# A change to a kernel

A Trainium2 kernel in raw Bass. Each change is traced through the code before it is run; then its result is given, and at the end why.

## The inputs

From the reference program:

~~~python
D_MODEL = 2048
BATCH = 1
SEQ = 256
DEPTH = 2
GRID_W = 64
CTX_LEN = 256
N_MIXERS = 2
N_SSD = (DEPTH + 1) // 2
N_MLA = DEPTH // 2
SSD_EXPAND = 2
D_INNER = SSD_EXPAND * D_MODEL
SSD_HEAD_DIM = 64
SSD_HEADS = D_INNER // SSD_HEAD_DIM
SSD_GROUPS = 8
SSD_STATE = 128
SSD_CONV = 5
SSD_CHUNK = 128
SSD_GN = SSD_GROUPS * SSD_STATE
CONV_CH = D_INNER + 2 * SSD_GN
SSD_IN = 2 * D_INNER + 2 * SSD_GN + 2 * SSD_HEADS
DT_MIN = 1e-3
DT_MAX = 1e-1
MLA_HEADS = 16
Q_RANK = 512
KV_RANK = 512
QK_NOPE = 128
QK_ROPE = 64
V_DIM = 128
MLA_GATE = MLA_HEADS * V_DIM
MLA_IN = Q_RANK + KV_RANK + QK_ROPE + MLA_GATE
ATTN_BLOCK = 128
ROPE_BASE = 10000.0
ALPHA = (2 * DEPTH) ** 0.25
BETA = (8 * DEPTH) ** -0.25
LN_EPS = 1e-5
RMS_EPS = 1e-6
kernel_name = 'hybrid_ssd_mla_deepnorm_prefix'
_drawn_inputs = setup_inputs
def setup_inputs(seed: int = 0) -> dict:
    key = jax.random.key(seed)
    ks = iter(jax.random.split(key, 40))
    def nrm(shape, scale):
        return jax.random.normal(next(ks), shape, jnp.float32) * scale
    def unif(shape, lo, hi):
        return jax.random.uniform(next(ks), shape, jnp.float32, lo, hi)
    dt0 = jnp.exp(unif((N_SSD, 2, SSD_HEADS), math.log(DT_MIN), math.log(DT_MAX)))
    return {
        'x': nrm((BATCH, SEQ, D_MODEL), 1.0),
        'c': nrm((BATCH, D_MODEL), 1.0),
        'ctx': nrm((BATCH, CTX_LEN, D_MODEL), 1.0),
        'c_ctx': nrm((D_MODEL,), 1.0),
        'ada_w': nrm((DEPTH, D_MODEL, 3 * D_MODEL), D_MODEL ** -0.5),
        'ada_b': nrm((DEPTH, 3 * D_MODEL), 0.02),
        'ln_g': 1.0 + nrm((DEPTH, D_MODEL), 0.05),
        'ln_b': nrm((DEPTH, D_MODEL), 0.02),
        'ssd_w_in': nrm((N_SSD, D_MODEL, SSD_IN), D_MODEL ** -0.5),
        'ssd_conv_w': nrm((N_SSD, SSD_CONV, CONV_CH), SSD_CONV ** -0.5),
        'ssd_conv_b': nrm((N_SSD, CONV_CH), 0.02),
        'ssd_dt_bias': dt0 + jnp.log(-jnp.expm1(-dt0)),
        'ssd_a_log': jnp.log(unif((N_SSD, 2, SSD_HEADS), 1.0, 16.0)),
        'ssd_d': 1.0 + nrm((N_SSD, SSD_HEADS), 0.1),
        'ssd_norm_w': 1.0 + nrm((N_SSD, D_INNER), 0.05),
        'ssd_w_out': nrm((N_SSD, D_INNER, D_MODEL), BETA * D_INNER ** -0.5),
        'mla_w_in': nrm((N_MLA, D_MODEL, MLA_IN), D_MODEL ** -0.5),
        'mla_q_norm': 1.0 + nrm((N_MLA, Q_RANK), 0.05),
        'mla_kv_norm': 1.0 + nrm((N_MLA, KV_RANK), 0.05),
        'mla_w_uq': nrm((N_MLA, Q_RANK, MLA_HEADS * (QK_NOPE + QK_ROPE)), Q_RANK ** -0.5),
        'mla_w_ukv': nrm((N_MLA, KV_RANK, MLA_HEADS * (QK_NOPE + V_DIM)), KV_RANK ** -0.5),
        'mla_w_o': nrm((N_MLA, MLA_GATE, D_MODEL), BETA * MLA_GATE ** -0.5),
    }
def setup_inputs(seed=0):
    import zlib
    import numpy as np
    out = dict(_drawn_inputs(seed))
    spreads = {}
    factors = {'ctx': 3.468,
     'ada_b': 5.238,
     'ssd_conv_b': 8.0,
     'ssd_d': 8.0,
     'ssd_norm_w': 5.28,
     'mla_q_norm': 8.0,
     'mla_kv_norm': 8.0}
    for name, (base, spread) in spreads.items():
        noise = np.random.default_rng([zlib.crc32(name.encode()), seed]).standard_normal(out[name].shape)
        drawn = base * np.exp(spread * noise) if base else spread * noise
        out[name] = __import__('jax').numpy.asarray(drawn.astype(out[name].dtype))
    for name, factor in factors.items():
        out[name] = (out[name] * factor).astype(out[name].dtype)
    return out
~~~

## The kernel

This version passes the check below. Parts that the changes do not touch are left out, as marked.

~~~python
from contextlib import ExitStack
import numpy as np
import concourse.bass as bass
from concourse import mybir
F32 = mybir.dt.float32
F32R = mybir.dt.float32r
ALU = mybir.AluOpType
ACT = mybir.ActivationFunctionType
AX = mybir.AxisListType
P = 128
D = 2048
KT = D // P
T = 512
TC = 256
NC = T // P
GROUPS = 8
GT = 4
HG = 8
HD = 64
TAPS = 5
RING = 4
UNIT = 1024
RANK = 512
HEADS = 16
SCALE = (128 + 64) ** -0.5
ALPHA = 4 ** 0.25
LN_EPS = 1e-5
RMS_EPS = 1e-6
DT_UNITS = 2
PROJ_UNITS = 20
WOUT_AT = DT_UNITS + GROUPS * PROJ_UNITS
WOUT_UNITS = 16
MLA_AT = WOUT_AT + 4 * WOUT_UNITS
GATE_UNITS = 32
LATENT_UNITS = 18
HEAD_AT = MLA_AT + GATE_UNITS + LATENT_UNITS
HEAD_UNITS = 7
WO_AT = HEAD_AT + 4 * HEAD_UNITS
WO_UNITS = 8
UNITS = WO_AT + 4 * WO_UNITS
SPLIT_AHEAD = 3
# ... lines 42 to 45 left out
ADAL = 64
ADA_K = D // GROUPS
ADA_UNITS = 16
ADA_DOTS = 8
CONV_AT = 0
NORM_AT = CONV_AT + GROUPS * 36
ADA0_AT = NORM_AT + 32
ADAL_AT = ADA0_AT + 32
LNG_AT = ADAL_AT + 64
LNB_AT = LNG_AT + 16
QN_AT = LNB_AT + 16
KVN_AT = QN_AT + 4
COND_AT = KVN_AT + 4
PARS = COND_AT + 32
DT_ROW, WST_ROW, ECS_ROW, ETOT_ROW, A_ROW, D_ROW = 0, 8, 16, 24, 32, 40
TAB_ROWS = 41
LINKS_PER_GROUP = 60
STEPS = [(0, 0), (0, 1), (0, 2), (0, 3), (1, 1), (1, 0), (1, 3), (1, 2)]
DIAG = [0, 1, 3, 2]
READS_STATE = [n for n in range(8) if n not in (0, 4)]
MAKES_STATE = [n for n in range(8) if n not in (3, 7)]
SUM_BANK = [3, 6]
X_BANK = [6, 7, 4, 5]
class Step:
    def __init__(self, eng, sem):
        self.eng, self.sem, self.base, self.n = eng, sem, 0, 0
    def link(self, ins):
        self.n += 1
        ins.then_inc(self.sem, 1)
        self.eng.wait_ge(self.sem, self.base + self.n)
    def enter(self, i, start, per):
        self.base, self.n = i * per + start, 0
    def leave(self, turns, start, per):
        assert self.n == per, f"{self.n} links in a turn"
        self.base, self.n = start + turns * per, 0
def program(nc, hbm):
    with ExitStack() as ctx:
        def sem(name):
            return ctx.enter_context(nc.semaphore(name))
        place = [-(-nc.sbuf_base // 32) * 32]
        def sb(name, shape, dtype=F32):
            t = nc.alloc_sbuf_tensor_at(name, [P] + shape, dtype, offset=place[0])
            place[0] += int(np.prod(shape)) * 4
            place[0] = -(-place[0] // 32) * 32
            assert place[0] <= nc.sbuf_usable_end, (name, place[0])
            return t
# ... lines 92 to 108 left out
        region_l = place[0]
# ... lines 110 to 113 left out
        place[0] = region_l
        ada = sb("ada", [2, 4, ADA_K])
        condg = sb("condg", [2, ADA_K])
        part = sb("part", [ADAL, 2])
        sz = sb("sz", [NC, T])
        pad = sb("pad", [2, 2, TC + TAPS - 1])
        xbc = sb("xbc", [6, T])
        ccur = sb("ccur", [T])
        xtok = sb("xtok", [NC, T])
        y_t = xtok
        btok = sb("btok", [NC, P])
# ... lines 125 to 136 left out
        normg = sb("normg", [4])
        place[0] = region_u
        y_all = sb("y_all", [2 * KT, T])
        place[0] = region_l
        r_c = sb("r_c", [2, D])
        r_x = sb("r_x", [2, D])
        yr_hi = sb("yr_hi", [2, 2, T], F32R)
        yr_lo = sb("yr_lo", [2, 2, T], F32R)
        region_rows = place[0]
        gate0 = sb("gate0", [2, D])
        wtmp = sb("wtmp", [2, T])
        place[0] = region_rows
# ... lines 149 to 151 left out
        place[0] = region_l
        sq = sb("sq", [2, T])
        rsd = sb("rsd", [2, T])
        gate1 = sb("gate1", [D])
        place[0] = region_l + 2 * D * 4 * 2
        gates = sb("gates", [HEADS, TC])
        cq = sb("cq", [4, TC])
        ckv = sb("ckv", [4, T])
        cq_hi = sb("cq_hi", [4, TC], F32R)
        cq_lo = sb("cq_lo", [4, TC], F32R)
        ckv_hi = sb("ckv_hi", [4, T], F32R)
        ckv_lo = sb("ckv_lo", [4, T], F32R)
        kr = sb("kr", [T])
        trig = sb("trig", [2, TC])
        rot = sb("rot", [P])
        place[0] = region_u
# ... lines 168 to 177 left out
        place[0] = region_h
        rows1 = sb("rows1", [2, D])
        ps = ctx.enter_context(nc.psum_tensor("ps", [P, 8, T], F32))
# ... lines 181 to 186 left out
        hi_ready, lo_ready, w_used = sem("hi_ready"), sem("lo_ready"), sem("w_used")
        ada0_pe, ada0_dve, ada_used = sem("ada0_pe"), sem("ada0_dve"), sem("ada_used")
        condg_loaded, condg_ready, am_ready = sem("condg_loaded"), sem("condg_ready"), sem("am_ready")
# ... lines 190 to 197 left out
        pads_clear, tile_full, tile_evac, pad_ready = (
            sem("pads_clear"), sem("tile_full"), sem("tile_evac"), sem("pad_ready"))
        conv_done, silu_done = sem("conv_done"), sem("silu_done")
        xt_full, xtok_ready, bt_full, btok_ready = (
            sem("xt_full"), sem("xtok_ready"), sem("bt_full"), sem("btok_ready"))
        cb_full, cbs_ready, slice_ready = sem("cb_full"), sem("cbs_ready"), sem("slice_ready")
# ... lines 204 to 209 left out
            sem("gated"), sem("sq_done"), sem("var_ready"), sem("root_ready"), sem("y_normed"))
        ada_taken = sem("ada_taken")
        yt_full, yt_evac, y_spilled = sem("yt_full"), sem("yt_evac"), sem("y_spilled")
        y_loaded, res_loaded = sem("y_loaded"), sem("res_loaded")
        g0_full, g0_taken, g0_taken_act = sem("g0_full"), sem("g0_taken"), sem("g0_taken_act")
        yhi_ready, ylo_ready, wo_full, wo_taken = (
            sem("yhi_ready"), sem("ylo_ready"), sem("wo_full"), sem("wo_taken"))
# ... lines 217 to 239 left out
        block = ctx.enter_context(nc.Block())
        @block.sync
        def _(sp):
            def load_unit(s, slot, first=False):
                if not first:
                    sp.wait_ge(lo_ready, s - RING + 1)
                sp.dma_start(raw[:, slot, :], hbm["stream"][s]).then_inc(raw_loaded[slot], 16)
# ... lines 247 to 270 left out
            def load_ada(g, n):
                for u in (2 * n, 2 * n + 1):
                    if u >= 2:
                        sp.wait_ge(ada_used, g * ADA_UNITS * ADA_DOTS + (u - 1) * ADA_DOTS)
                    elif not isinstance(g, int) or g > 0:
                        sp.wait_ge(ada_used, g * ADA_UNITS * ADA_DOTS + (u - 1) * ADA_DOTS)
                    sp.dma_start(ada[:, u % 2], hbm["ada"][g * ADA_UNITS + u]).then_inc(ada_loaded[u % 2], 16)
            def load_group(g, proj):
                for j in range(PROJ_UNITS):
                    if proj:
                        load_unit(DT_UNITS + PROJ_UNITS * (g + 1) + j, (DT_UNITS + j) % RING)
                    if j == 6:
                        if not isinstance(g, int) or g > 0:
                            sp.wait_ge(ada_used, g * ADA_UNITS * ADA_DOTS)
                        sp.dma_start(condg[:], hbm["cond_groups"][g].to_broadcast([P, 2, ADA_K])).then_inc(
                            condg_loaded, 16)
                    if j % 2 == 0 and j >= 8:
                        load_ada(g, j // 2 - 4)
                load_ada(g, 6)
                load_ada(g, 7)
            load_group(0, True)
            with sp.Fori(1, GROUPS - 1) as i:
                load_group(i, True)
            for s in range(WOUT_AT, WOUT_AT + RING):
                load_unit(s, s % RING)
            load_group(GROUPS - 1, False)
            sp.wait_ge(w_used, WOUT_AT)
            for g in range(GROUPS):
                if g >= GROUPS - 1:
                    sp.wait_ge(y_spilled, 16 * GROUPS)
                elif g == 0:
                    sp.wait_ge(y_spilled, 16 * (GROUPS - 1))
                sp.dma_start(y_all[:, g * GT:g * GT + GT, :], hbm["y"][g]).then_inc(y_loaded, 16)
            sp.wait_ge(y_normed, GROUPS)
            sp.wait_ge(ada_taken, GROUPS)
            for n, rows in enumerate((r_c, r_x)):
                sp.dma_start(rows[:], hbm["x_tm"][2 * n:2 * n + 2].rearrange("c p n -> p c n")).then_inc(
                    res_loaded, 16)
            with sp.Fori(0, 2) as i:
                for b in range(2):
                    for u in range(WOUT_UNITS):
                        k = b * WOUT_UNITS + u + RING
                        load_unit(WOUT_AT + k + i * 2 * WOUT_UNITS, (WOUT_AT + k) % RING)
            sp.wait_ge(wo_taken, NC * 6)
            for n in range(2):
                sp.dma_start(rows0[:, n, :], hbm["ln_rows"][0, n].to_broadcast([P, D])).then_inc(rows0_loaded, 16)
            sp.dma_start(trig[:], hbm["trig"]).then_inc(trig_loaded, 16)
            sp.dma_start(rot[:], hbm["consts"][2]).then_inc(rot_loaded, 16)
            with sp.Fori(0, (UNITS - MLA_AT - RING) // RING - 1) as i:
                for q in range(RING):
# ... lines 321 to 331 left out
        def _(pool):
            def low(s, slot):
                pool.wait_ge(hi_ready, s + 1)
                nc.gpsimd.tensor_tensor(w_lo[:, slot], raw[:, slot], w_hi[:, slot].bitcast(F32),
                                        ALU.subtract).then_inc(lo_ready, 1)
            ahead = DT_UNITS + PROJ_UNITS + SPLIT_AHEAD
            for s in range(ahead):
                low(s, s % RING)
            def group(g, proj):
                for j in range(PROJ_UNITS):
                    if proj:
                        low(g * PROJ_UNITS + (ahead + j), (ahead + j) % RING)
                    h, odd = divmod(j, 2)
                    if odd and h < 8:
                        c = DIAG[h // 2]
                        pool.wait_ge(slice_ready, g + 1)
                        pool.wait_ge(seg_full, g * 8 + h)
                        for n, a in enumerate((a_hi, a_lo)):
                            for d in range(2):
                                heads = a[:, 2 * c + d, h % 2 * 4:h % 2 * 4 + 4].bitcast(F32)
                                ins = nc.gpsimd.tensor_tensor(
                                    am[:, n, d], tri[:, d].bitcast(F32).unsqueeze(1).to_broadcast([P, 4, P]),
                                    heads.unsqueeze(2).to_broadcast([P, 4, P]), ALU.mult)
                        ins.then_inc(am_ready, 1)
            pool.wait_ge(consts_ready, 1)
            group(0, True)
            with pool.Fori(1, GROUPS - 1) as i:
                group(i, True)
            group(GROUPS - 1, False)
            at = ahead + PROJ_UNITS * (GROUPS - 1)
            with pool.Fori(0, (UNITS - at) // RING) as i:
                for q in range(RING):
                    low(i * RING + (at + q), (at + q) % RING)
# ... lines 365 to 367 left out
        def _(act):
            step = Step(act, act_step)
            def split_high(s, slot, turn=None, first=False):
                act.wait_ge(raw_loaded[slot], 16 * turn)
                if not first:
                    act.wait_ge(w_used, s - RING + 1)
                nc.scalar.activation(w_hi[:, slot], raw[:, slot], ACT.Copy).then_inc(hi_ready, 1)
# ... lines 375 to 404 left out
            def silu_tiles(g):
                for t in range(6):
                    act.wait_ge(conv_done, 6 * g + t + 1)
                    nc.scalar.activation(xbc[:, t], xbc[:, t], ACT.Silu).then_inc(silu_done, 1)
            def silu_z(g):
                for c in range(NC):
                    act.wait_ge(w_used, DT_UNITS + PROJ_UNITS * (g + 1))
                    nc.scalar.activation(sz[:, c], ps[:, c], ACT.Silu).then_inc(tile_evac, 1)
# ... lines 413 to 420 left out
                    nc.scalar.activation(xw[:], xw[:], ACT.Exp).then_inc(cs_exp, 1)
            silu_tiles(0)
            silu_z(0)
            def group(g, proj):
                for j in range(PROJ_UNITS):
                    if proj:
                        s = DT_UNITS + PROJ_UNITS + j + SPLIT_AHEAD
                        act.wait_ge(raw_loaded[s % RING], 16 * (s // RING + 1) + g * 16 * (PROJ_UNITS // RING))
                        act.wait_ge(w_used, g * PROJ_UNITS + (s - RING + 1))
                        nc.scalar.activation(w_hi[:, s % RING], raw[:, s % RING], ACT.Copy).then_inc(hi_ready, 1)
                        if j % 2 == 0 and 2 <= j < 14:
                            evac_tile(g + 1, j // 2 - 1)
                    if j == 1:
                        for c in range(NC):
                            act.wait_ge(xt_full, NC * g + c + 1)
                            act.wait_ge(y_spilled, 16 * g)
                            act.wait_ge(gated, NC * g)
                            nc.scalar.activation(xtok[:, c], ps[:, X_BANK[c]], ACT.Copy).then_inc(xtok_ready, 1)
                    if j == 2:
                        act.wait_ge(bt_full, g + 1)
                        act.wait_ge(st_full, 6 * g)
                        nc.scalar.activation(btok[:].rearrange("p c n -> p (c n)"), ps[:, 6], ACT.Copy).then_inc(btok_ready, 1)
                    if j == 3:
                        act.wait_ge(condg_loaded, 16 * g + 16)
                        nc.scalar.activation(condg[:], condg[:], ACT.Silu).then_inc(condg_ready, 1)
                    if j % 2 == 0 and 2 <= j < 18:
                        h = j // 2 - 1
                        act.wait_ge(seg_full, 8 * g + h + 1)
                        act.wait_ge(yd_full, 8 * g + max(h - 1, 0))
                        nc.scalar.activation(em[:, h % 2].rearrange("p a n -> p (a n)"), ps[:, 4 + h % 2],
                                             ACT.Exp).then_inc(decay_ready, 1)
                    if j in (13, 15, 17, 19):
                        m = (j - 13) // 2
                        c = STEPS[4 + m][1]
                        act.wait_ge(gated, NC * g + m + 1)
                        nc.scalar.activation(sz[:, c], y[:, c], ACT.Square,
                                             accum_out=stat[:, c:c + 1]).then_inc(sq_done, 1)
                act.wait_ge(var_ready, g + 1)
                nc.scalar.activation(stat[:, 8:12], stat[:, 4:8], ACT.Sqrt).then_inc(root_ready, 1)
                if proj:
                    silu_tiles(g + 1)
                    silu_z(g + 1)
                for k in range(GT):
                    act.wait_ge(yt_full, GT * g + k + 1)
                    nc.scalar.activation(y_t[:, k], ps[:, 4 + k], ACT.Copy,
                                         scale=normg[:, k:k + 1]).then_inc(yt_evac, 1)
                act.wait_ge(yt_evac, GT * g + GT)
                act.dma_start(hbm["y"][g], y_t[:]).then_inc(y_spilled, 16)
            group(0, True)
            with act.Fori(1, GROUPS - 1) as i:
                group(i, True)
            group(GROUPS - 1, False)
            act.wait_ge(y_spilled, 16 * GROUPS)
            for b in range(4):
                act.wait_ge(g0_full, b + 1)
                nc.scalar.activation(gate0[:, 0, b * T:b * T + T], ps[:, b], ACT.Copy).then_inc(g0_taken_act, 1)
            def y_high(q_next, kt, slot):
                nc.scalar.activation(yr_hi[:, slot], y_all[:, kt:kt + 2], ACT.Copy).then_inc(yhi_ready, 1)
            act.wait_ge(y_loaded, 16 * GROUPS)
            y_high(0, 0, 0)
            with act.Fori(0, 2) as i:
                for b in range(2):
                    for u in range(WOUT_UNITS):
                        s = WOUT_AT + b * WOUT_UNITS + u + SPLIT_AHEAD
                        split_high(i * 2 * WOUT_UNITS + s, s % RING, turn=i * (2 * WOUT_UNITS // RING) + (s // RING + 1))
                        y_high(None, 2 * ((u + 1) % WOUT_UNITS), (u + 1) % 2)
            act.wait_ge(lnvar_ready, 1)
            nc.scalar.activation(stat[:, 20:24], stat[:, 16:20], ACT.Sqrt).then_inc(lnroot_ready, 1)
            for k in range(KT):
                act.wait_ge(utmp_ready, KT + k + 1)
                nc.scalar.activation(u_hi[:, k], utmp1[:, k % 2], ACT.Copy).then_inc(uhi_ready, 1)
            with act.Fori(0, 4) as i:
                for t in range(4):
# ... lines 494 to 568 left out
        def _(dve):
# ... lines 570 to 650 left out
            def conv_weights(g_next):
                if isinstance(g_next, int):
                    src = par[:, CONV_AT + 36 * g_next:CONV_AT + 36 * g_next + 36]
                else:
                    src = par[:, bass.ds(g_next * 36 + CONV_AT, 36)]
                link(vec.tensor_copy(convg[:], src))
            def conv(g, t):
                out = xbc[:, t].rearrange("p (s n) -> p s n", s=2)
                dve.wait_ge(tile_evac, 10 * g + t + 1)
                if not (isinstance(g, int) and g == 0):
                    dve.wait_ge(xt_full, NC * g)
                    dve.wait_ge(bt_full, g)
                    dve.wait_ge(cb_full, g)
                link(vec.tensor_scalar(out, pad[:, t % 2, :, 0:TC], convg[:, 5 * t:5 * t + 1],
                                       convg[:, 30 + t:31 + t], ALU.mult, ALU.add))
                for j in range(1, TAPS):
                    ins = vec.scalar_tensor_tensor(out=out, in0=pad[:, t % 2, :, j:j + TC],
                                                   scalar=convg[:, 5 * t + j:5 * t + j + 1], in1=out,
                                                   op0=ALU.mult, op1=ALU.add)
                    if j < TAPS - 1:
                        link(ins)
                ins.then_inc(conv_done, 1)
            conv_weights(0)
            for t in range(6):
                conv(0, t)
            def group(g, proj):
                if isinstance(g, int):
                    src = tab[:, :, g * HG:g * HG + HG]
                    nsrc = par[:, NORM_AT + GT * g:NORM_AT + GT * g + GT]
# ... lines 680 to 706 left out
                def weighed(h):
                    c = DIAG[h // 2]
                    row = lambda d, a: gt[:, DT_ROW + 2 * c + d, h % 2 * 4 + a:h % 2 * 4 + a + 1]
                    for a in range(4):
                        ins = vec.tensor_scalar(tmp[:, a * P:a * P + P], cbs[:, 0, c], row(0, a), None, ALU.mult)
                    link(ins)
                    for a in range(4):
                        ins = vec.scalar_tensor_tensor(out=tmp[:, a * P:a * P + P], in0=cbs[:, 1, c], scalar=row(1, a),
                                                       in1=tmp[:, a * P:a * P + P], op0=ALU.mult, op1=ALU.add)
                    link(ins)
                    dve.wait_ge(decay_ready, 8 * g + h + 1)
                    vec.tensor_tensor(em[:, h % 2], em[:, h % 2], tmp[:].rearrange("p (a n) -> p a n", a=4),
                                      ALU.mult).then_inc(m_ready, 1)
                def ada_share(n):
                    if n == 0:
                        dve.wait_ge(condg_ready, g + 1)
                    dve.wait_ge(m_ready, 8 * g + n + 1)
                    for u in (2 * n, 2 * n + 1):
                        dve.wait_ge(ada_loaded[u % 2], g * 16 * (ADA_UNITS // 2) + 16 * (u // 2 + 1))
                        for t in range(4):
                            for s in range(2):
                                m = u * ADA_DOTS + 2 * t + s
                                if m >= 2:
                                    dve.wait_ge(ada_used, g * ADA_UNITS * ADA_DOTS + (m - 1))
                                vec.scalar_tensor_tensor(
                                    out=tmp[:, s * ADA_K:s * ADA_K + ADA_K], in0=ada[:, u % 2, t], scalar=1.0, in1=condg[:, s],
                                    op0=ALU.mult, op1=ALU.mult, accum_out=part[:, 4 * u + t, s:s + 1]).then_inc(ada_used, 1)
                    dve.wait_ge(ada_used, g * ADA_UNITS * ADA_DOTS + (2 * n + 2) * ADA_DOTS)
                dve.wait_ge(xtok_ready, NC * g + NC)
                dve.wait_ge(cbs_ready, g + 1)
                state_x(0)
                for n in range(8):
                    d, c = STEPS[n]
                    weighed(n)
                    if n in READS_STATE:
                        dve.wait_ge(yo_full, 6 * g + READS_STATE.index(n) + 1)
                        dve.wait_ge(m_ready, 8 * g + n + 1)
                        vec.tensor_tensor(heads(tmp[:]), heads(ps[:, 7]), per_head(ECS_ROW + 2 * c + d),
# ... lines 745 to 760 left out
                    if n % 2 == 1:
                        own = DIAG[n // 2]
                        dve.wait_ge(yd_full, 8 * g + n + 1)
                        vec.tensor_tensor(y[:, own], y[:, own], ps[:, 6], ALU.add).then_inc(yd_taken, 1)
                        dve.wait_ge(yd_taken, 4 * g + n // 2 + 1)
                    if d == 1:
                        dve.wait_ge(tile_evac, 10 * g + 7 + c)
                        vec.tensor_tensor(y[:, c], y[:, c], sz[:, c], ALU.mult).then_inc(gated, 1)
                    if proj and 1 <= n < 7:
                        conv(g + 1, n - 1)
                    if n < 7:
                        ada_share(n)
                dve.wait_ge(sq_done, NC * g + NC)
# ... lines 774 to 786 left out
                group(i, True)
            step.leave(GROUPS - 2, start, LINKS_PER_GROUP)
            group(GROUPS - 1, False)
            dve.wait_ge(y_spilled, 16 * GROUPS)
            for b in range(4):
                dve.wait_ge(g0_full, 4 + b + 1)
                vec.tensor_copy(gate0[:, 1, b * T:b * T + T], ps[:, 4 + b]).then_inc(g0_taken, 1)
            dve.wait_ge(g0_taken, 4)
            dve.wait_ge(g0_taken_act, 4)
            vec.memset(wtmp[:, 0], 0.0).then_inc(wo_taken, 2 * NC)
            def y_low(q_next, kt, slot):
                dve.wait_ge(yhi_ready, q_next)
                vec.tensor_tensor(yr_lo[:, slot], y_all[:, kt:kt + 2], yr_hi[:, slot].bitcast(F32),
                                  ALU.subtract).then_inc(ylo_ready, 1)
            y_low(1, 0, 0)
            start = step.base + step.n
            with dve.Fori(0, 2) as i:
                step.enter(i, start, 2 * NC)
                for b in range(2):
                    for u in range(WOUT_UNITS):
                        y_low(i * 2 * WOUT_UNITS + (b * WOUT_UNITS + u + 2), 2 * ((u + 1) % WOUT_UNITS), (u + 1) % 2)
                    dve.wait_ge(res_loaded, 32)
                    for c in range(NC):
                        col = bass.ds(i * 2 * T + b * T, T)
                        dve.wait_ge(w_used, i * 2 * WOUT_UNITS + (WOUT_AT + (b + 1) * WOUT_UNITS))
                        link(vec.tensor_tensor(wtmp[:, c % 2], ps[:, 4 * b + c], gate0[:, c // 2, col], ALU.mult))
                        rows = (r_c if c < 2 else r_x)[:, c % 2, col]
                        vec.scalar_tensor_tensor(out=rows, in0=rows, scalar=ALPHA, in1=wtmp[:, c % 2],
                                                 op0=ALU.mult, op1=ALU.add).then_inc(wo_taken, 1)
            step.leave(2, start, 2 * NC)
            def normalise(rows, n, var_sem, root_sem, at):
                for c in range(n):
                    for q in range(4):
                        ins = vec.bn_stats(bn[:, c, 6 * q:6 * q + 6], rows[c][:, q * T:q * T + T])
                    link(ins)
                    link(vec.bn_aggr(stat[:, 48 + 2 * c:50 + 2 * c], bn[:, c]))
                    ins = vec.tensor_scalar(stat[:, at + c:at + c + 1], stat[:, 49 + 2 * c:50 + 2 * c], LN_EPS, None, ALU.add)
                ins.then_inc(var_sem, 1)
                dve.wait_ge(root_sem, 1)
                link(vec.reciprocal(stat[:, 56:56 + n], stat[:, at + 4:at + 4 + n]))
            dve.wait_ge(wo_taken, NC * 6)
            rows = [r_c[:, 0], r_c[:, 1], r_x[:, 0], r_x[:, 1]]
            normalise(rows, 4, lnvar_ready, lnroot_ready, 16)
            for c in range(4):
# ... lines 831 to 947 left out
        def _(pe):
            mm = nc.tensor.matmul
            def product(out, lhs, rhs, first, last):
                mm(out, lhs[0], rhs[0], start=first, stop=False)
                mm(out, lhs[0], rhs[1], start=False, stop=False)
                return mm(out, lhs[1], rhs[0], start=False, stop=last)
            def weights(slot, cols):
                view = lambda w: w[:, slot].rearrange("p (k n) -> p k n", n=cols)
                return view(w_hi), view(w_lo)
# ... lines 957 to 974 left out
            def project(g, j):
                pe.wait_ge(lo_ready, PROJ_UNITS * g + (DT_UNITS + j + 1))
                slot = (DT_UNITS + j) % RING
                if j < 12:
                    t, half = divmod(j, 2)
                    w = weights(slot, P)
                    if half == 0:
                        if isinstance(g, int) and g == 0 and t < 4:
                            pe.wait_ge(dt_abs, 1)
                        else:
                            pe.wait_ge(tile_evac, 10 * g + max(t - 3, 0))
                    for k in range(8):
                        kt = half * 8 + k
                        ins = product(ps[:, t % 4], (w[0][:, k], w[1][:, k]), (u_hi[:, kt], u_lo[:, kt]),
                                      kt == 0, kt == KT - 1)
                else:
                    u = j - 12
                    w = weights(slot, T)
                    if u == 0:
                        pe.wait_ge(tile_evac, 10 * g + 6)
                    for c in range(NC):
                        for k in range(2):
                            kt = 2 * u + k
                            cols = slice(c * P, c * P + P)
                            ins = product(ps[:, c], (u_hi[:, kt, cols], u_lo[:, kt, cols]),
                                          (w[0][:, k], w[1][:, k]), kt == 0, kt == KT - 1)
                ins.then_inc(w_used, 1)
# ... lines 1002 to 1064 left out
                        ins = mm(ps[:, 6, hd * HD:hd * HD + HD], em[:, n % 2, a], xtok[:, c, hd * HD:hd * HD + HD],
                                 start=True, stop=True)
                    ins.then_inc(yd_full, 1)
            def group(g, proj):
                for j in range(PROJ_UNITS):
                    scan(g, j)
                    if proj:
                        project(g + 1, j)
                pe.wait_ge(y_normed, g + 1)
                pe.wait_ge(yd_taken, 4 * g + 4)
                for k in range(GT):
                    for c in range(NC):
                        ins = nc.tensor.transpose(ps[:, 4 + k, c * P:c * P + P], y[:, c, k * P:k * P + P], ident[:])
                    ins.then_inc(yt_full, 1)
# ... lines 1079 to 1082 left out
            group(GROUPS - 1, False)
            pe.wait_ge(ada_taken, GROUPS)
            pe.wait_ge(yt_evac, GT * GROUPS)
            pe.wait_ge(tile_evac, 10 * GROUPS)
            for s in range(2):
                for t in range(KT):
                    ins = mm(ps[:, 4 * s + t // 4, t % 4 * P:t % 4 * P + P],
                             modl[:, t, s:s + 1].to_broadcast([P, P]), ident[:], start=True, stop=True)
                    if t % 4 == 3:
                        ins.then_inc(g0_full, 1)
            with pe.Fori(0, 2) as i:
                for b in range(2):
                    pe.wait_ge(wo_taken, i * 2 * NC + (b + 1) * NC)
                    for u in range(WOUT_UNITS):
                        at = b * WOUT_UNITS + u
                        pe.wait_ge(ylo_ready, i * 2 * WOUT_UNITS + (at + 1))
                        pe.wait_ge(lo_ready, i * 2 * WOUT_UNITS + (WOUT_AT + at + 1))
                        w = weights((WOUT_AT + at) % RING, T)
                        for c in range(NC):
                            cols = slice(c * P, c * P + P)
                            for k in range(2):
                                ins = product(ps[:, 4 * b + c], (yr_hi[:, u % 2, k, cols], yr_lo[:, u % 2, k, cols]),
                                              (w[0][:, k], w[1][:, k]), u == 0 and k == 0,
                                              u == WOUT_UNITS - 1 and k == 1)
                        ins.then_inc(w_used, 1)
            pe.wait_ge(ln_ready, 4)
            for k in range(KT):
                if k >= 4:
# ... lines 1111 to 1274 left out
    def a(name):
        return np.asarray(inp[name])
# ... lines 1277 to 1287 left out
    kr = m_in[:, 1024:1088]
# ... lines 1289 to 1307 left out
    def tiles(vec):
        return vec.reshape(-1, P).T
# ... lines 1310 to 1312 left out
        cols = np.concatenate([np.arange(g * T, (g + 1) * T), inner + np.arange(g * P, (g + 1) * P),
                               inner + 1024 + np.arange(g * P, (g + 1) * P)])
# ... lines 1315 to 1331 left out
def kernel(**inputs):
# ... lines 1333 to 1336 left out
    hbm = {k[3:]: nc.dram_tensor(k, v.shape, F32, kind="ExternalInput").ap() for k, v in arrays.items()}
    hbm["y"] = nc.dram_tensor("inner_rows", (GROUPS, P, GT, T), F32, kind="Internal").ap()
    hbm["out"] = nc.dram_tensor("out", (1, TC, D), F32, kind="ExternalOutput").ap()
# ... lines 1340 to 1343 left out
~~~

## The check

Each version is built for the chip and then run in the instruction-level simulator with its race detector on. The run must end, and the outputs must be finite and agree with the reference within bounds. A version can fail by a data race, a semaphore race, a deadlock, NaN or inf, wrong values, a read of memory that it has not written, or a refusal by the build. The simulator fills memory that was never written with NaN and refuses most reads of bytes that still belong to an earlier tile.

## Change 1, to the kernel above

~~~diff
--- before.py
+++ after.py
@@ -30,6 +30,8 @@
 PROJ_UNITS = 20
 WOUT_AT = DT_UNITS + GROUPS * PROJ_UNITS
 WOUT_UNITS = 16
+EARLY = WOUT_UNITS - 2
+EARLY_FROM = 4
 MLA_AT = WOUT_AT + 4 * WOUT_UNITS
 GATE_UNITS = 32
 LATENT_UNITS = 18
@@ -116,8 +118,10 @@
         condg = sb("condg", [2, ADA_K])
         part = sb("part", [ADAL, 2])
         sz = sb("sz", [NC, T])
+        region_y = place[0]
         pad = sb("pad", [2, 2, TC + TAPS - 1])
         xbc = sb("xbc", [6, T])
+        after_xbc = place[0]
         ccur = sb("ccur", [T])
         xtok = sb("xtok", [NC, T])
         y_t = xtok
@@ -139,9 +143,11 @@
         y_all = sb("y_all", [2 * KT, T])
         place[0] = region_l
         r_c = sb("r_c", [2, D])
-        r_x = sb("r_x", [2, D])
+        place[0] = region_y
         yr_hi = sb("yr_hi", [2, 2, T], F32R)
         yr_lo = sb("yr_lo", [2, 2, T], F32R)
+        assert place[0] <= after_xbc
+        r_x = sb("r_x", [2, D])
         region_rows = place[0]
         gate0 = sb("gate0", [2, D])
         wtmp = sb("wtmp", [2, T])
@@ -153,15 +159,16 @@
         sq = sb("sq", [2, T])
         rsd = sb("rsd", [2, T])
         gate1 = sb("gate1", [D])
-        place[0] = region_l + 2 * D * 4 * 2
         gates = sb("gates", [HEADS, TC])
+        kr = sb("kr", [T])
+        assert place[0] <= region_y + 16384
+        place[0] = region_rows
         cq = sb("cq", [4, TC])
         ckv = sb("ckv", [4, T])
         cq_hi = sb("cq_hi", [4, TC], F32R)
         cq_lo = sb("cq_lo", [4, TC], F32R)
         ckv_hi = sb("ckv_hi", [4, T], F32R)
         ckv_lo = sb("ckv_lo", [4, T], F32R)
-        kr = sb("kr", [T])
         trig = sb("trig", [2, TC])
         rot = sb("rot", [P])
         place[0] = region_u
@@ -210,7 +217,7 @@
             sem("gated"), sem("sq_done"), sem("var_ready"), sem("root_ready"), sem("y_normed"))
         ada_taken = sem("ada_taken")
         yt_full, yt_evac, y_spilled = sem("yt_full"), sem("yt_evac"), sem("y_spilled")
-        y_loaded, res_loaded = sem("y_loaded"), sem("res_loaded")
+        y_loaded, res_loaded = [sem(f"y_loaded{g}") for g in range(GROUPS - 1)], sem("res_loaded")
         g0_full, g0_taken, g0_taken_act = sem("g0_full"), sem("g0_taken"), sem("g0_taken_act")
         yhi_ready, ylo_ready, wo_full, wo_taken = (
             sem("yhi_ready"), sem("ylo_ready"), sem("wo_full"), sem("wo_taken"))
@@ -275,43 +282,47 @@
                     elif not isinstance(g, int) or g > 0:
                         sp.wait_ge(ada_used, g * ADA_UNITS * ADA_DOTS + (u - 1) * ADA_DOTS)
                     sp.dma_start(ada[:, u % 2], hbm["ada"][g * ADA_UNITS + u]).then_inc(ada_loaded[u % 2], 16)
-            def load_group(g, proj):
+            def load_cond(g):
+                if not isinstance(g, int) or g > 0:
+                    sp.wait_ge(ada_used, g * ADA_UNITS * ADA_DOTS)
+                sp.dma_start(condg[:], hbm["cond_groups"][g].to_broadcast([P, 2, ADA_K])).then_inc(condg_loaded, 16)
+            def load_group(g):
                 for j in range(PROJ_UNITS):
-                    if proj:
-                        load_unit(DT_UNITS + PROJ_UNITS * (g + 1) + j, (DT_UNITS + j) % RING)
+                    load_unit(DT_UNITS + PROJ_UNITS * (g + 1) + j, (DT_UNITS + j) % RING)
                     if j == 6:
-                        if not isinstance(g, int) or g > 0:
-                            sp.wait_ge(ada_used, g * ADA_UNITS * ADA_DOTS)
-                        sp.dma_start(condg[:], hbm["cond_groups"][g].to_broadcast([P, 2, ADA_K])).then_inc(
-                            condg_loaded, 16)
+                        load_cond(g)
                     if j % 2 == 0 and j >= 8:
                         load_ada(g, j // 2 - 4)
                 load_ada(g, 6)
                 load_ada(g, 7)
-            load_group(0, True)
+            load_group(0)
             with sp.Fori(1, GROUPS - 1) as i:
-                load_group(i, True)
+                load_group(i)
             for s in range(WOUT_AT, WOUT_AT + RING):
                 load_unit(s, s % RING)
-            load_group(GROUPS - 1, False)
             sp.wait_ge(w_used, WOUT_AT)
-            for g in range(GROUPS):
-                if g >= GROUPS - 1:
-                    sp.wait_ge(y_spilled, 16 * GROUPS)
+            for g in range(GROUPS - 1):
+                if g == GROUPS - 2:
+                    sp.wait_ge(y_spilled, 16 * (GROUPS - 1))
                 elif g == 0:
-                    sp.wait_ge(y_spilled, 16 * (GROUPS - 1))
-                sp.dma_start(y_all[:, g * GT:g * GT + GT, :], hbm["y"][g]).then_inc(y_loaded, 16)
+                    sp.wait_ge(y_spilled, 16 * (GROUPS - 2))
+                sp.dma_start(y_all[:, g * GT:g * GT + GT, :], hbm["y"][g]).then_inc(y_loaded[g], 16)
+            load_cond(GROUPS - 1)
+            load_ada(GROUPS - 1, 0)
+            for j in range(RING, PROJ_UNITS):
+                load_unit(WOUT_AT + j, (WOUT_AT + j) % RING)
+                if j % 2 == 0 and j < 18:
+                    load_ada(GROUPS - 1, j // 2 - 1)
+            late = WOUT_AT + PROJ_UNITS
             sp.wait_ge(y_normed, GROUPS)
             sp.wait_ge(ada_taken, GROUPS)
             for n, rows in enumerate((r_c, r_x)):
                 sp.dma_start(rows[:], hbm["x_tm"][2 * n:2 * n + 2].rearrange("c p n -> p c n")).then_inc(
                     res_loaded, 16)
-            with sp.Fori(0, 2) as i:
-                for b in range(2):
-                    for u in range(WOUT_UNITS):
-                        k = b * WOUT_UNITS + u + RING
-                        load_unit(WOUT_AT + k + i * 2 * WOUT_UNITS, (WOUT_AT + k) % RING)
-            sp.wait_ge(wo_taken, NC * 6)
+            with sp.Fori(0, (MLA_AT + RING - late) // RING) as i:
+                for q in range(RING):
+                    load_unit(i * RING + (late + q), (late + q) % RING)
+            sp.wait_ge(wo_taken, NC * 4)
             for n in range(2):
                 sp.dma_start(rows0[:, n, :], hbm["ln_rows"][0, n].to_broadcast([P, D])).then_inc(rows0_loaded, 16)
             sp.dma_start(trig[:], hbm["trig"]).then_inc(trig_loaded, 16)
@@ -339,8 +350,6 @@
                 low(s, s % RING)
             def group(g, proj):
                 for j in range(PROJ_UNITS):
-                    if proj:
-                        low(g * PROJ_UNITS + (ahead + j), (ahead + j) % RING)
                     h, odd = divmod(j, 2)
                     if odd and h < 8:
                         c = DIAG[h // 2]
@@ -353,12 +362,17 @@
                                     am[:, n, d], tri[:, d].bitcast(F32).unsqueeze(1).to_broadcast([P, 4, P]),
                                     heads.unsqueeze(2).to_broadcast([P, 4, P]), ALU.mult)
                         ins.then_inc(am_ready, 1)
+                    if proj:
+                        low(g * PROJ_UNITS + (ahead + j), (ahead + j) % RING)
+                    elif 0 <= j - EARLY_FROM < EARLY:
+                        s = WOUT_AT + SPLIT_AHEAD + j - EARLY_FROM
+                        low(s, s % RING)
             pool.wait_ge(consts_ready, 1)
             group(0, True)
             with pool.Fori(1, GROUPS - 1) as i:
                 group(i, True)
             group(GROUPS - 1, False)
-            at = ahead + PROJ_UNITS * (GROUPS - 1)
+            at = WOUT_AT + SPLIT_AHEAD + EARLY
             with pool.Fori(0, (UNITS - at) // RING) as i:
                 for q in range(RING):
                     low(i * RING + (at + q), (at + q) % RING)
@@ -421,8 +435,23 @@
                     nc.scalar.activation(xw[:], xw[:], ACT.Exp).then_inc(cs_exp, 1)
             silu_tiles(0)
             silu_z(0)
+            def y_high(u):
+                u = u % WOUT_UNITS
+                nc.scalar.activation(yr_hi[:, u % 2], y_all[:, 2 * u:2 * u + 2], ACT.Copy).then_inc(yhi_ready, 1)
             def group(g, proj):
                 for j in range(PROJ_UNITS):
+                    if not proj and j == EARLY_FROM - 1:
+                        act.wait_ge(bt_full, GROUPS)
+                        act.wait_ge(cbs_ready, GROUPS)
+                        act.wait_ge(y_loaded[0], 16)
+                        y_high(0)
+                    if not proj and 0 <= j - EARLY_FROM < EARLY:
+                        u = j - EARLY_FROM
+                        s = WOUT_AT + u + SPLIT_AHEAD
+                        split_high(s, s % RING, turn=s // RING + 1)
+                        if u + 1 < EARLY:
+                            act.wait_ge(y_loaded[(u + 1) // 2], 16)
+                            y_high(u + 1)
                     if proj:
                         s = DT_UNITS + PROJ_UNITS + j + SPLIT_AHEAD
                         act.wait_ge(raw_loaded[s % RING], 16 * (s // RING + 1) + g * 16 * (PROJ_UNITS // RING))
@@ -462,28 +491,29 @@
                     silu_z(g + 1)
                 for k in range(GT):
                     act.wait_ge(yt_full, GT * g + k + 1)
-                    nc.scalar.activation(y_t[:, k], ps[:, 4 + k], ACT.Copy,
-                                         scale=normg[:, k:k + 1]).then_inc(yt_evac, 1)
-                act.wait_ge(yt_evac, GT * g + GT)
-                act.dma_start(hbm["y"][g], y_t[:]).then_inc(y_spilled, 16)
+                    dst = y_t[:, k] if proj else y_all[:, GT * g + k]
+                    nc.scalar.activation(dst, ps[:, 4 + k], ACT.Copy, scale=normg[:, k:k + 1]).then_inc(yt_evac, 1)
+                if proj:
+                    act.wait_ge(yt_evac, GT * g + GT)
+                    act.dma_start(hbm["y"][g], y_t[:]).then_inc(y_spilled, 16)
             group(0, True)
             with act.Fori(1, GROUPS - 1) as i:
                 group(i, True)
             group(GROUPS - 1, False)
-            act.wait_ge(y_spilled, 16 * GROUPS)
+            act.wait_ge(yt_evac, GT * GROUPS)
+            y_high(EARLY)
             for b in range(4):
                 act.wait_ge(g0_full, b + 1)
-                nc.scalar.activation(gate0[:, 0, b * T:b * T + T], ps[:, b], ACT.Copy).then_inc(g0_taken_act, 1)
-            def y_high(q_next, kt, slot):
-                nc.scalar.activation(yr_hi[:, slot], y_all[:, kt:kt + 2], ACT.Copy).then_inc(yhi_ready, 1)
-            act.wait_ge(y_loaded, 16 * GROUPS)
-            y_high(0, 0, 0)
-            with act.Fori(0, 2) as i:
-                for b in range(2):
-                    for u in range(WOUT_UNITS):
-                        s = WOUT_AT + b * WOUT_UNITS + u + SPLIT_AHEAD
-                        split_high(i * 2 * WOUT_UNITS + s, s % RING, turn=i * (2 * WOUT_UNITS // RING) + (s // RING + 1))
-                        y_high(None, 2 * ((u + 1) % WOUT_UNITS), (u + 1) % 2)
+                nc.scalar.activation(gate0[:, 0, b * T:b * T + T], ps[:, 4 + b], ACT.Copy).then_inc(g0_taken_act, 1)
+            for u in range(EARLY, WOUT_UNITS):
+                s = WOUT_AT + u + SPLIT_AHEAD
+                split_high(s, s % RING, turn=s // RING + 1)
+                y_high(u + 1)
+            with act.Fori(0, 3) as i:
+                for u in range(WOUT_UNITS):
+                    s = WOUT_AT + WOUT_UNITS + u + SPLIT_AHEAD
+                    split_high(i * WOUT_UNITS + s, s % RING, turn=i * (WOUT_UNITS // RING) + (s // RING + 1))
+                    y_high(u + 1)
             act.wait_ge(lnvar_ready, 1)
             nc.scalar.activation(stat[:, 20:24], stat[:, 16:20], ACT.Sqrt).then_inc(lnroot_ready, 1)
             for k in range(KT):
@@ -673,6 +703,11 @@
             conv_weights(0)
             for t in range(6):
                 conv(0, t)
+            def y_low(count, u):
+                dve.wait_ge(yhi_ready, count)
+                u = u % WOUT_UNITS
+                vec.tensor_tensor(yr_lo[:, u % 2], y_all[:, 2 * u:2 * u + 2], yr_hi[:, u % 2].bitcast(F32),
+                                  ALU.subtract).then_inc(ylo_ready, 1)
             def group(g, proj):
                 if isinstance(g, int):
                     src = tab[:, :, g * HG:g * HG + HG]
@@ -738,6 +773,8 @@
                 for n in range(8):
                     d, c = STEPS[n]
                     weighed(n)
+                    if not proj and 2 * n < EARLY:
+                        y_low(2 * n + 1, 2 * n)
                     if n in READS_STATE:
                         dve.wait_ge(yo_full, 6 * g + READS_STATE.index(n) + 1)
                         dve.wait_ge(m_ready, 8 * g + n + 1)
@@ -766,8 +803,10 @@
                     if d == 1:
                         dve.wait_ge(tile_evac, 10 * g + 7 + c)
                         vec.tensor_tensor(y[:, c], y[:, c], sz[:, c], ALU.mult).then_inc(gated, 1)
-                    if proj and 1 <= n < 7:
-                        conv(g + 1, n - 1)
+                    if proj and n < 6:
+                        conv(g + 1, n)
+                    if not proj and 2 * n + 1 < EARLY:
+                        y_low(2 * n + 2, 2 * n + 1)
                     if n < 7:
                         ada_share(n)
                 dve.wait_ge(sq_done, NC * g + NC)
@@ -787,33 +826,35 @@
                 group(i, True)
             step.leave(GROUPS - 2, start, LINKS_PER_GROUP)
             group(GROUPS - 1, False)
-            dve.wait_ge(y_spilled, 16 * GROUPS)
+            for u in range(EARLY, WOUT_UNITS):
+                y_low(u + 1, u)
             for b in range(4):
                 dve.wait_ge(g0_full, 4 + b + 1)
                 vec.tensor_copy(gate0[:, 1, b * T:b * T + T], ps[:, 4 + b]).then_inc(g0_taken, 1)
+            for u in range(2):
+                y_low(WOUT_UNITS + u + 1, u)
             dve.wait_ge(g0_taken, 4)
             dve.wait_ge(g0_taken_act, 4)
-            vec.memset(wtmp[:, 0], 0.0).then_inc(wo_taken, 2 * NC)
-            def y_low(q_next, kt, slot):
-                dve.wait_ge(yhi_ready, q_next)
-                vec.tensor_tensor(yr_lo[:, slot], y_all[:, kt:kt + 2], yr_hi[:, slot].bitcast(F32),
-                                  ALU.subtract).then_inc(ylo_ready, 1)
-            y_low(1, 0, 0)
+            dve.wait_ge(res_loaded, 32)
+            def add_block(block, bank):
+                col = bass.ds(block * T, T)
+                for c in range(NC):
+                    dve.wait_ge(w_used, block * WOUT_UNITS + (WOUT_AT + WOUT_UNITS))
+                    link(vec.tensor_tensor(wtmp[:, c % 2], ps[:, bank + c], gate0[:, c // 2, col], ALU.mult))
+                    rows = (r_c if c < 2 else r_x)[:, c % 2, col]
+                    vec.scalar_tensor_tensor(out=rows, in0=rows, scalar=ALPHA, in1=wtmp[:, c % 2],
+                                             op0=ALU.mult, op1=ALU.add).then_inc(wo_taken, 1)
+            add_block(0, 0)
             start = step.base + step.n
-            with dve.Fori(0, 2) as i:
-                step.enter(i, start, 2 * NC)
-                for b in range(2):
-                    for u in range(WOUT_UNITS):
-                        y_low(i * 2 * WOUT_UNITS + (b * WOUT_UNITS + u + 2), 2 * ((u + 1) % WOUT_UNITS), (u + 1) % 2)
-                    dve.wait_ge(res_loaded, 32)
-                    for c in range(NC):
-                        col = bass.ds(i * 2 * T + b * T, T)
-                        dve.wait_ge(w_used, i * 2 * WOUT_UNITS + (WOUT_AT + (b + 1) * WOUT_UNITS))
-                        link(vec.tensor_tensor(wtmp[:, c % 2], ps[:, 4 * b + c], gate0[:, c // 2, col], ALU.mult))
-                        rows = (r_c if c < 2 else r_x)[:, c % 2, col]
-                        vec.scalar_tensor_tensor(out=rows, in0=rows, scalar=ALPHA, in1=wtmp[:, c % 2],
-                                                 op0=ALU.mult, op1=ALU.add).then_inc(wo_taken, 1)
-            step.leave(2, start, 2 * NC)
+            with dve.Fori(1, 3) as i:
+                step.enter(i - 1, start, NC)
+                for u in range(WOUT_UNITS):
+                    y_low(i * WOUT_UNITS + (u + 3), u + 2)
+                add_block(i, 4)
+            step.leave(2, start, NC)
+            for u in range(WOUT_UNITS - 2):
+                y_low(3 * WOUT_UNITS + u + 3, u + 2)
+            add_block(3, 4)
             def normalise(rows, n, var_sem, root_sem, at):
                 for c in range(n):
                     for q in range(4):
@@ -824,7 +865,7 @@
                 ins.then_inc(var_sem, 1)
                 dve.wait_ge(root_sem, 1)
                 link(vec.reciprocal(stat[:, 56:56 + n], stat[:, at + 4:at + 4 + n]))
-            dve.wait_ge(wo_taken, NC * 6)
+            dve.wait_ge(wo_taken, NC * 4)
             rows = [r_c[:, 0], r_c[:, 1], r_x[:, 0], r_x[:, 1]]
             normalise(rows, 4, lnvar_ready, lnroot_ready, 16)
             for c in range(4):
@@ -1065,9 +1106,26 @@
                         ins = mm(ps[:, 6, hd * HD:hd * HD + HD], em[:, n % 2, a], xtok[:, c, hd * HD:hd * HD + HD],
                                  start=True, stop=True)
                     ins.then_inc(yd_full, 1)
+            def wout_unit(block, u, bank):
+                pe.wait_ge(ylo_ready, block * WOUT_UNITS + (u + 1))
+                pe.wait_ge(lo_ready, block * WOUT_UNITS + (WOUT_AT + u + 1))
+                w = weights((WOUT_AT + u) % RING, T)
+                for c in range(NC):
+                    if u == 0 and bank:
+                        pe.wait_ge(wo_taken, block * NC + (c + 1 - NC))
+                    cols = slice(c * P, c * P + P)
+                    for k in range(2):
+                        ins = product(ps[:, bank + c], (yr_hi[:, u % 2, k, cols], yr_lo[:, u % 2, k, cols]),
+                                      (w[0][:, k], w[1][:, k]), u == 0 and k == 0,
+                                      u == WOUT_UNITS - 1 and k == 1)
+                ins.then_inc(w_used, 1)
             def group(g, proj):
                 for j in range(PROJ_UNITS):
                     scan(g, j)
+                    if not proj and 0 <= j - EARLY_FROM < EARLY:
+                        if j == EARLY_FROM:
+                            pe.wait_ge(tile_evac, 10 * GROUPS)
+                        wout_unit(0, j - EARLY_FROM, 0)
                     if proj:
                         project(g + 1, j)
                 pe.wait_ge(y_normed, g + 1)
@@ -1083,28 +1141,19 @@
             group(GROUPS - 1, False)
             pe.wait_ge(ada_taken, GROUPS)
             pe.wait_ge(yt_evac, GT * GROUPS)
-            pe.wait_ge(tile_evac, 10 * GROUPS)
             for s in range(2):
+                if s == 1:
+                    pe.wait_ge(g0_taken_act, 4)
                 for t in range(KT):
-                    ins = mm(ps[:, 4 * s + t // 4, t % 4 * P:t % 4 * P + P],
+                    ins = mm(ps[:, 4 + t // 4, t % 4 * P:t % 4 * P + P],
                              modl[:, t, s:s + 1].to_broadcast([P, P]), ident[:], start=True, stop=True)
                     if t % 4 == 3:
                         ins.then_inc(g0_full, 1)
-            with pe.Fori(0, 2) as i:
-                for b in range(2):
-                    pe.wait_ge(wo_taken, i * 2 * NC + (b + 1) * NC)
-                    for u in range(WOUT_UNITS):
-                        at = b * WOUT_UNITS + u
-                        pe.wait_ge(ylo_ready, i * 2 * WOUT_UNITS + (at + 1))
-                        pe.wait_ge(lo_ready, i * 2 * WOUT_UNITS + (WOUT_AT + at + 1))
-                        w = weights((WOUT_AT + at) % RING, T)
-                        for c in range(NC):
-                            cols = slice(c * P, c * P + P)
-                            for k in range(2):
-                                ins = product(ps[:, 4 * b + c], (yr_hi[:, u % 2, k, cols], yr_lo[:, u % 2, k, cols]),
-                                              (w[0][:, k], w[1][:, k]), u == 0 and k == 0,
-                                              u == WOUT_UNITS - 1 and k == 1)
-                        ins.then_inc(w_used, 1)
+                wout_unit(0, EARLY + s, 0)
+            pe.wait_ge(g0_taken, 4)
+            with pe.Fori(1, 4) as i:
+                for u in range(WOUT_UNITS):
+                    wout_unit(i, u, 4)
             pe.wait_ge(ln_ready, 4)
             for k in range(KT):
                 if k >= 4:
~~~

### Trace

1. Hunks in order.
- Constants: EARLY=14, EARLY_FROM=4.
- Layout: `region_y` and `after_xbc` are added. yr_hi/yr_lo move onto pad+xbc and r_x after them. gate0, wtmp and cq.. shift; gates and kr move down.
- `y_loaded` becomes seven semaphores.
- SP: last-group loads are interleaved, group 7's y is not reloaded, and unit loops are re-split. The wo_taken target is 16.
- Pool: `am` comes before `low`, with early lows in the last group and a new `at`.
- ACT: early y_high and splits; group 7 evacuates into y_all; gate0 is read from banks 4..7.
- DVE: y_low inside group 7, conv one step earlier, add_block.
- PE: wout_unit from j=4 in banks 0..3, gate matmuls in banks 4..7, later blocks in banks 4..7.

2. Byte offsets from region_l: ada 8192, condg 2048, part 512 and sz 8192 give region_y=18944. pad is 2·2·260·4=4160 and xbc 12288, so after_xbc=35392. yr_hi+yr_lo take 16384, to 35328, so `assert place[0] <= after_xbc` holds. r_x is 35328..51712, so region_rows=51712 (was 49152). sq+rsd+gate1 is 16384, gates end at 32768, kr at 34816; the limit 35328 holds. cq.. through rot end at 51712+39424=91136, against 90624 before: growth of 512.

3. Does yr_hi/yr_lo overwrite live pad or xbc? ACT waits `xt_full` at j=1, then `bt_full, GROUPS`, `cbs_ready, GROUPS` before y_high(0). The DVE waits yhi_ready before each yr_lo write, so it inherits these. The last conv reading pad is conv(7,5) in group 6, and silu_tiles(7) waited conv_done. The conv of earlier groups already overwrote tile 5 before the last scan step, so later steps do not read C there. Covered by those waits.

4. r_x now lies on xbc's last 64 bytes, ccur, xtok (37440..45632), btok (to 47680) and 4032 bytes of an unseen tensor. xtok is the spill source y_t of groups 0 to 6, but group 7 now writes `y_all[:, GT * g + k]`, so no spill of group 7 reads it. The yd matmuls precede yd_taken and y_normed. The transposes read `y` after y_normed; the declaration of y is left out, so whether it starts at 47680 cannot be read. This stays an open risk, not a finding.

5. y_all at region_u: SP waits `w_used, WOUT_AT` (162), so all projections are finished. y_spilled 96 covers spills 0..5 and cannot be met early, since the group 6 spill is issued after ACT waited 96. Group 6 waits 112. Unit u reads tiles 2u, 2u+1, group u//2; y_high(u+1) waits `y_loaded[(u + 1) // 2]`. Units 14 and 15 read tiles 28..31, written by ACT, after `yt_evac, GT * GROUPS`.

6. Unit counts. Pool group 6 ends at low(25+120+19=164); the last group lows 165..178; `at`=179. The loop runs (336-179)//4=39 times, to 334, leaving 335. The old loop from 165 left 333..335, so a remainder must sit in the left-out lines; its form is not visible. SP: 162..165, then 166..181, then 182 with 12 turns to 229. The old loop also ended at 229. ACT splits 165..178, then 179, 180, then 48 from 181 to 228, as before.

7. Slot reuse. At unit u, `split_high` waits w_used s-3=162+u, so unit u-1 is consumed before y_high(u+1) rewrites its slot. y_high(14) follows the wait for 175 at j=17, which covers unit 12. Raw turns: s=165 gives turn 42, 166..169 likewise consecutive, matching one load per slot per four units.

8. Can group 7 lock? First trips: ACT j=3 gives yhi 1; DVE n=0 gives ylo 1; PE j=4 unit 0 takes w_used to 163. ACT j=4 gives yhi 2; DVE late n=0 gives ylo 2; PE j=5 runs unit 1. ACT j=5 needs 163 and raw 166, loaded before load_ada(7,1). Unit 167 follows load_ada(7,1), which needs ada_share(0), already reached.
Middle, n=4: weighed needs ACT j=10; y_low(9) needs ACT j=11; y_low(10) needs ACT j=12. ACT j=13 waits the first gated, which comes in n=4 before late y_low. n=5: yhi 11 comes at the top of ACT j=13, before any wait for gated 2 at j=15.
Last: n=6 y_low(14) needs ACT j=16; PE unit 13 at j=17 needs ylo 14 and lo_ready 176 (low(175), Pool j=14). n=7 adds none. scan's waits are left out. The ACT-on-PE lag equals that of project(g+1,j), but the dependency of unit 2n+1 on late n is new. For odd n that passes through yd_full n+1, which needs yd(n) at scan 2n+5 or earlier. For n=7 any scan is at most 19, consistent.

9. Pool order: am now precedes low of its own j, so in the groups with `proj` am(h) waits on less than before. Its input low at j=2h needs ACT j=2h and PE j=2h-1; formerly, in those groups, it needed PE j=2h. No new cycle.

10. conv(g+1,n) at step n: needs evac tile n, which ACT issues at j=2n+2 just before decay h=n, already awaited by weighed(n). bt_full was awaited by ACT before decay 0, cbs_ready by DVE. The link count stays 60: six convs still run. conv_weights for g+1 is left out, but any place in the group before the step loop still precedes step 0.

11. PSUM: PE waits `tile_evac, 10 * GROUPS` before banks 0..3. Seg uses 4/5, yd 6, yo 7. SUM_BANK's bank 3 use is unseen, but unit 0 also waits ylo_ready, which carries cbs_ready. Gate s=0 fills banks 4..7 after yt_evac; s=1 waits `g0_taken_act, 4`; ACT reads after g0_full 1..4, DVE after 5..8. Block 1 waits g0_taken 4. No two engines access a bank at the same time, the condition the Trainium skill sets under PSUM bank collisions.

12. Tail: y_low(15), then 16 needs yhi 16, from ACT after four gate copies and split 179 (w_used 176, met). PE unit 15 needs ylo 16, issued before the DVE waits g0_full 5. y_low(17), (18) need w_used 177 and 178. Then add_block(0) needs 178 and res_loaded. Block 1 c=0 waits wo_taken 1, c=3 waits 4; block 2 waits 5..8, block 1's reads of the same banks. DVE i=1 counts 19..34; count 34 needs unit 31 used, which does not need block 1's adds. i=2 gives 35..50, the last 51..64. wo_taken totals 16=NC*4, used by SP and DVE. step.enter(i-1) counts 4 links, matching leave(2,start,NC).

13. gate0 (51712 up) is written after g0_full, after yt_evac, so neither y nor normg is still read. rows0 waits wo_taken 16, so gate0's reads are over. gates and kr overlay yr_* well after the last wout unit; r_x is untouched by them, while r_c was already overlaid by sq/rsd/gate1.

14. Nothing printed fails. The riskiest access is the r_x load over the bytes after btok, ordered by `sp.wait_ge(y_normed, GROUPS)` and `sp.wait_ge(ada_taken, GROUPS)`; it closes if those bytes are not y. Next is the lock-step of group 7, closed as far as shown by step 8. The forecast is a pass.

Verdict before the run: it passes the check (chance of passing: 73 in 100).

### Result

The version passed the check.

## Why change 1 passed

A near version deadlocked:

~~~text
DeadlockException: Deadlock detected!
simulate(): machine quiescent with 9 timeline(s) still parked — deadlock:
  Core 0: SP waits for DVE, DVE waits for ACT, ACT waits for SP.
  The program has branches, so an instruction said to be still to come may never run.
  Core 0: SP is stuck at I-718 (DMACopy, kernel.py:284): ada_used (Sem120) is 992 and must be >= 1000. DVE I-5174 (TensorScalarPtr, kernel.py:768) would add 1, but comes 11 instructions after I-5156, where DVE is stuck; 31 more instructions would add to it.
[cut]
~~~

From that version to this one (the hunks that bear on the fault; one other is left out):

~~~diff
--- before.py
+++ after.py
@@ -283,22 +283,20 @@
                         sp.wait_ge(ada_used, g * ADA_UNITS * ADA_DOTS + (u - 1) * ADA_DOTS)
                     sp.dma_start(ada[:, u % 2], hbm["ada"][g * ADA_UNITS + u]).then_inc(ada_loaded[u % 2], 16)
-            def load_group(g, proj):
+            def load_cond(g):
+                if not isinstance(g, int) or g > 0:
+                    sp.wait_ge(ada_used, g * ADA_UNITS * ADA_DOTS)
+                sp.dma_start(condg[:], hbm["cond_groups"][g].to_broadcast([P, 2, ADA_K])).then_inc(condg_loaded, 16)
+            def load_group(g):
                 for j in range(PROJ_UNITS):
-                    if proj:
-                        load_unit(DT_UNITS + PROJ_UNITS * (g + 1) + j, (DT_UNITS + j) % RING)
-                    elif RING <= j - EARLY_FROM < EARLY:
-                        load_unit(WOUT_AT + j - EARLY_FROM, (WOUT_AT + j - EARLY_FROM) % RING)
+                    load_unit(DT_UNITS + PROJ_UNITS * (g + 1) + j, (DT_UNITS + j) % RING)
                     if j == 6:
-                        if not isinstance(g, int) or g > 0:
-                            sp.wait_ge(ada_used, g * ADA_UNITS * ADA_DOTS)
-                        sp.dma_start(condg[:], hbm["cond_groups"][g].to_broadcast([P, 2, ADA_K])).then_inc(
-                            condg_loaded, 16)
+                        load_cond(g)
                     if j % 2 == 0 and j >= 8:
                         load_ada(g, j // 2 - 4)
                 load_ada(g, 6)
                 load_ada(g, 7)
-            load_group(0, True)
+            load_group(0)
             with sp.Fori(1, GROUPS - 1) as i:
-                load_group(i, True)
+                load_group(i)
             for s in range(WOUT_AT, WOUT_AT + RING):
                 load_unit(s, s % RING)
@@ -310,8 +308,11 @@
                     sp.wait_ge(y_spilled, 16 * (GROUPS - 2))
                 sp.dma_start(y_all[:, g * GT:g * GT + GT, :], hbm["y"][g]).then_inc(y_loaded[g], 16)
-            load_group(GROUPS - 1, False)
-            late = WOUT_AT + EARLY
-            for s in range(late, late + RING):
-                load_unit(s, s % RING)
+            load_cond(GROUPS - 1)
+            load_ada(GROUPS - 1, 0)
+            for j in range(RING, PROJ_UNITS):
+                load_unit(WOUT_AT + j, (WOUT_AT + j) % RING)
+                if j % 2 == 0 and j < 18:
+                    load_ada(GROUPS - 1, j // 2 - 1)
+            late = WOUT_AT + PROJ_UNITS
             sp.wait_ge(y_normed, GROUPS)
             sp.wait_ge(ada_taken, GROUPS)
~~~

The tightest place is the last group's lock-step of SP, ACT and DVE. `y_low(2 * n + 1, 2 * n)` at n=6 needs yhi_ready 13. ACT gives that at j=15, only after `split_high` of unit 176 (WOUT_AT+14). So unit 176 must be loaded without waiting for `ada_share(6)`.

`load_unit(WOUT_AT + j, (WOUT_AT + j) % RING)` inside the ada loop ensures it. At j=14 it issues 176 after `load_ada(7, 5)`, whose waits go up to 896+80, so shares 0 to 4 suffice. Unit 177 (j=15) follows `load_ada(7, 6)`, which needs 992, so share 5. Unit 178 (j=16) precedes `load_ada(7, 7)`.

The near version loaded only WOUT_AT+4 to WOUT_AT+13 inside `load_group`, and 176 to 179 after it. SP stopped at ada_used 992, needing 1000 = 896+13·8, which is u=14 of `load_ada(7, 7)`. The missing 8 are the first unit of `ada_share(6)`. DVE was likely at the n=6 `y_low`, and ACT likely at `raw_loaded` for 176, the two waits the message does not name. The 32 additions still to come are the dots from 992 to 1024. The rule, from the code: a queue issues in order, so a load placed behind a wait inherits it.

On a chip. No chip run of this version is shown, and a pass in the simulator leaves that open.

The trace in hindsight. The forecast was right. Step 8 decided it, but only partly. It placed unit 167 behind `load_ada(7,1)` and then followed ACT, DVE and PE through n=4 to n=6 without placing units 176 to 178 against `load_ada(7, 5)` to `load_ada(7, 7)`, where the near version locked. Steps 3, 4, 8, 9 and 11 rested in part on left-out lines, `scan` and declarations among them: the last reads of xbc, the tensor after btok, yd at "scan 2n+5", and the SUM_BANK use. The result settles the doubt of step 4 for the simulator, and the Pool remainder of step 6, unit 335, must be covered by left-out lines.

To carry over. When weight loads and another stream's loads share one in-order DMA queue, place every load, the last few above all, against the waits in front of it, and check that no consumer needed to release such a wait needs a load queued behind it.
